# Two-layer trunk: top-k sparse attention with convolution branch, then spatial gating

A Trainium2 kernel in Tile, and a series of changes to it. Each change is traced through the code, then its result is given.

The kernel splits activations and weights into a high and a low F32R part and projects with three TensorE matmuls per contraction tile, accumulating in tagged PSUM banks. Layer 0 scores keys with an indexer, finds a per-row threshold by search in `topk`, turns it into an additive bias in `mask`, and runs attention block by block in `attend`. While attention runs, the generator `self.side` is advanced by `BEFORE` steps up front and by `FILL` credits per round, so that the remaining projections of `ATTN_TILES` and the first output tiles share TensorE with the logits and transposes. Logit rows live in `S`, whose scores are no longer needed after `mask`, and weights rotate through one-slot tags. Tracked tile dependencies and slot releases order the engines, and TensorE keeps program order inside the `manual_schedule` block.

## The inputs

The reference program's inputs, by name, type and shape:

~~~text
x_prompt: float32 [1, 1024, 1024]
x_sample: float32 [1, 64, 1024]
cache_a_k: float32 [1, 1, 512, 2, 64]
cache_a_v: float32 [1, 1, 512, 2, 64]
cache_a_kidx: float32 [1, 1, 512, 64]
state_b_conv: float32 [1, 1, 2, 512]
c_prompt: float32 [1, 1024]
c_sample: float32 [1, 1024]
ada_w: float32 [2, 1024, 3072]
ada_b: float32 [2, 3072]
norm_g: float32 [2, 1024]
ev_w_in: float32 [1, 1024, 3912]
ev_conv_w: float32 [1, 3, 512]
ev_w_out: float32 [1, 1024, 1024]
od_w_in: float32 [1, 1024, 3072]
od_ws: float32 [1, 8, 128, 128]
od_bs: float32 [1, 8, 128]
od_ln_g: float32 [1, 1024]
od_ln_b: float32 [1, 1024]
od_w_out: float32 [1, 1024, 1024]
final_g: float32 [1024]
~~~

## The kernel

This version passes the check below. Parts that the changes do not touch are left out, as marked.

~~~python
from contextlib import ExitStack, contextmanager
from itertools import chain
import numpy as np
import concourse.bass as bass
import concourse.tile as tile
from concourse import mybir
F32 = mybir.dt.float32
F32R = mybir.dt.float32r
BF = mybir.dt.bfloat16
I32 = mybir.dt.int32
AF = mybir.ActivationFunctionType
OP = mybir.AluOpType
PSUM = bass.MemoryType.PSUM
P = 128
D = 1024
KT = D // P
SEQ = 1024
DEC = 64
PAST = 512
TC = SEQ + 64
SO = SEQ
NBLK = SEQ // P
NS = PAST + DEC
TOPK_P = 256
TOPK_S = NS // 4
EPS = 1e-6
NEG = -3.0e38
MASK = -1.0e30
CHUNKS = ((0, 364), (364, 728), (728, TC))
OUT_CHUNKS = ((0, 448), (448, 832), (832, TC))
NCH = 3
CW = 448
def pieces(w):
    return [*range(0, w - P, P), w - P]
QI, KIWI, GA, K_, V_, Q_, GC, XIN, GB, GZ = range(10)
ATTN_TILES = [(Q_, 1), (Q_, 2), (Q_, 3), (GB, 0), (GB, 1), (GB, 2), (GA, 0), (GB, 3), (GA, 1), (GA, 2), (GA, 3)]
def even_tiles():
    col = {QI: 1280, KIWI: 1792, GA: 768, K_: 512, V_: 640, Q_: 0, GC: 2376, XIN: 2888, GB: 1864, GZ: 3400}
    order = [(QI, 0), (QI, 1), (QI, 2), (QI, 3), (KIWI, 0), (Q_, 0)] + [(GZ, c) for c in range(NGZ)]
    order += [(K_, 0), (V_, 0)]
    for c in range(4):
        order += [(GZ, c)] * (c >= NGZ) + [(GC, c), (XIN, c)]
    order += ATTN_TILES
    tiles = [(k, t, col[k] + t * P, 72 if k == KIWI else P) for k, t in order]
    return tiles
def odd_tiles():
    return ([("v", t, D + t * P) for t in range(KT)] + [("g", t, 2 * D + t * P) for t in range(KT)]
            + [("u", t, t * P) for t in range(KT)])
SBLK = list(range(2, NBLK)) + ["s"]
SW = [P * (b + 1) if b != "s" else NS for b in SBLK]
SOFF = [sum(SW[:i]) for i in range(len(SW))]
STOT = sum(SW)
NSB = len(SBLK)
ADA_EARLY = (0, 27)
NGZ = 1
WARM = (7, 3)
GROUPS = (((1, 2, 3, 6), 0, 0), ((4, 5), 1, 1), ((0,), 0, 1))
ACT_ROWS = sum((g[0] for g in GROUPS if g[2]), ())
COL = {j: n for n, j in enumerate(sum((g[0] for g in GROUPS), ()))}
SPANS = [slice(min(COL[j] for j in g[0]), max(COL[j] for j in g[0]) + 1) for g in GROUPS]
ORDER = [(0, 1, 2, 3, "s0", "s1", 6, "s2", "s3", 7, 5, 4)] + [(0, 7, 1, 6, 2, 5, 3, 4)] * 2 + [(0, 3, 1, 2, 4, 7, 5, 6)]
BEFORE = 459
FILL = (2.9, 5.0, 5.5, 6.0, 3.6)
LEAD, LAG = 4, 2
OUT_KTS = (4, 5, 6, 7, 0, 1, 2, 3)
def cut(n):
    k = (n + 511) // 512
    return k, n // k
class Trunk:
    def __init__(self, tc, ins, outs):
        self.tc, self.nc = tc, tc.nc
        self.i, self.o = ins, outs
        self.tags = ["pj"]
        self.attending, self.turn = False, 0
    @contextmanager
    def pool(self, name, side="left"):
        with self.tc.tile_pool(name=name, bufs=1, side=side, reuse_waits="tile") as p:
            yield p
    def bank(self, tag, name):
        if tag == ("av" if self.attending else "lg"):
            self.turn += 1
            if self.turn % (2 if self.attending else 3) == 0:
                tag = "x"
        return self.ps.tile([P, 512], F32, tag=tag, name=name, bufs={"pj": 2, "lg": 2, "pt": 2, "av": 1, "x": 1}[tag])
    def load(self, dst, src):
        self.lastload = self.nc.sync.dma_start(dst, src).ins
    def constants(self):
        nc, c = self.nc, self.cons
        self.ident = c.tile([P, P], F32, name="ident")
        with self.pool("iota", "right") as ip:
            jp = ip.tile([P, P], I32, name="jp")
            nc.gpsimd.iota(jp, pattern=[[1, P]], base=0, channel_multiplier=-1)
            nc.vector.tensor_scalar(self.ident, jp, 0.0, None, op0=OP.is_equal)
        self.ones = c.tile([P, 1], F32, name="ones")
        nc.vector.memset(self.ones, 1.0)
        self.nhalf = c.tile([P, 4], F32, name="nhalf")
        nc.vector.memset(self.nhalf, -0.5)
        self.cs = c.tile([P, KT, 32], F32, name="cs")
        nc.vector.memset(self.cs, 0.0)
        self.ct = c.tile([P, KT, 2], F32, name="ct")
        self.adab = c.tile([P, 2, 24], F32, name="adab")
        self.ng = c.tile([P, 2, KT], F32, name="ng")
        self.fg = c.tile([P, KT], F32, name="fg")
        self.mod = [c.tile([P, 24, 2], F32, name=f"mod{l}") for l in range(2)]
        self.modA = [c.tile([P, KT, 2], F32, name=f"modA{l}") for l in range(2)]
        self.convw = c.tile([P, 4, 3], F32, name="convw")
    def mod_col(self, u, g):
        if u < 4:
            return (2 * u + g) if g < 2 else (8 + 2 * u + g - 2)
        return 16 + (u - 4) * 4 + g
    def ada_steps(self, l, u, raw, halt=False):
# ... lines 112 to 119 left out
        rows = self.small.tile([P, P], F32, tag="ada_rows", name="ada_rows", bufs=1)
# ... lines 121 to 136 left out
    def ada_late(self, pool):
        halves = []
        units = [(0, 4), (0, 5), *((1, u) for u in range(6))]
        def load(n):
            if n < 2 * len(units):
                l, u = units[n // 2]
                q = n % 2
                m = n % 6
                if m < 4:
                    halves.append(pool.tile([P, 4, 512], F32, tag=f"ada{m}", name="ada"))
                else:
                    halves.append(self.bo[:, :, (m - 4) * 512:(m - 3) * 512])
                self.load(halves[n], self.i["ada_w"][l, u, :, 4 * q:4 * q + 4, :])
# ... lines 150 to 152 left out
        for i, (l, u) in enumerate(units):
            for k, _ in enumerate(self.ada_steps(l, u, lambda kt: halves[2 * i + kt // 4][:, kt % 4, :])):
                yield
                if k == 3:
# ... lines 157 to 159 left out
    def pace(self, after, n):
        with self.tc.issue_after(after):
            for _ in range(n):
                next(self.side, None)
    def rstd(self, name, w, *accs):
        nc = self.nc
        pt = self.bank("pt", name)
        n = len(pieces(w))
        for j, o in enumerate(pieces(w)):
            for i, acc in enumerate(accs):
                nc.tensor.matmul(pt[:, w + j:w + j + 1], acc[:, o:o + P], self.ones, start=i == 0,
                                 stop=i == len(accs) - 1)
        r = self.small.tile([P, 4], F32, tag="rs", name="rs", bufs=3)
        nc.vector.tensor_scalar(r[:, 0:n], pt[:, w:w + n], 1.0 / D, EPS, op0=OP.mult, op1=OP.add)
        nc.gpsimd.tensor_tensor(r[:, 0:n], r[:, 0:n], self.nhalf[:, 0:n], op=OP.pow)
        for j, o in enumerate(pieces(w)):
            nc.tensor.transpose(pt[:, o:o + P], r[:, j:j + 1].to_broadcast([P, P]), self.ident)
        return pt[:, 0:w]
    def weights(self, src, lo_eng="pool", pair=None):
        nc = self.nc
        pool, n = self.wslots.pop(0)
        self.wslots.append((pool, n))
        raw = pool.tile([P, KT, P], F32, tag=f"raw{n}", name="w_raw")
        self.load(raw, src)
        return self.weight_parts(raw, lo_eng, pair or (pool, n))
    def weight_parts(self, raw, lo_eng, place):
        nc = self.nc
        pool, n = place
        hi = pool.tile([P, KT, P], F32R, tag=f"whi{n}", name="w_hi")
        lo = pool.tile([P, KT, P], F32R, tag=f"wlo{n}", name="w_lo")
        nc.scalar.activation(hi, raw, AF.Copy)
        (nc.gpsimd if lo_eng == "pool" else nc.vector).tensor_sub(lo, raw, hi)
        return hi, lo
    def product(self, ps, w, c0, c1, kts=range(KT)):
        hi, lo = w
        mms = [(wt, at, kt) for kt in kts for wt, at in ((hi, self.ah), (hi, self.al), (lo, self.ah))]
        for n, (wt, at, kt) in enumerate(mms):
            last = self.nc.tensor.matmul(ps, wt[:, kt, :], at[:, kt, c0:c1], start=n == 0, stop=n == len(mms) - 1)
        return last.ins
    def steps(self, w, evac, chunks=range(NCH), n=2, tag=None):
        hi, lo = w
        k = 0
        for c in chunks:
            a, b = CHUNKS[c]
            if tag is None:
                self.tags = self.tags[1:] + self.tags[:1]
            ps = self.bank(tag or self.tags[-1], "pj")[:, 0:b - a]
            for kt in range(KT):
                for i, (wt, at) in enumerate(((hi, self.ah), (hi, self.al), (lo, self.ah))):
                    if k and k % n == 0:
                        yield
                    k += 1
                    self.nc.tensor.matmul(ps, wt[:, kt, :], at[:, kt, a:b], start=kt == 0 and i == 0,
                                          stop=kt == KT - 1 and i == 2)
            evac(c, ps)
    def project(self, w, evac, chunks=range(NCH)):
        for c in chunks:
            self.tags = self.tags[1:] + self.tags[:1]
            a, b = CHUNKS[c]
            ps = self.bank(self.tags[-1], "pj")[:, 0:b - a]
            last = self.product(ps, w, a, b)
            evac(c, ps)
        return last
    def split(self, hi, lo, src, lo_eng=None):
        self.nc.scalar.activation(hi, src, AF.Copy)
        (lo_eng or self.nc.vector).tensor_sub(lo, src, hi)
    def startup(self, sp):
        nc = self.nc
        x = [sp.tile([P, TC], F32, name=f"x{kt}") for kt in range(KT)]
# ... lines 229 to 233 left out
        raws = [sp.tile([P, KT, 512], F32, name=f"ada{u}") for u in range(4)]
        wraw = [pool.tile([P, KT, P], F32, tag=f"raw{m}", name="w_raw") for pool, m in self.wslots]
        def w_load(a, b):
            for n in range(2):
                self.load(wraw[n][:, a:b, :], self.i["w0"][n, :, a:b, :])
# ... lines 239 to 244 left out
        acc = sp.tile([P, TC], F32, name="acc0")
        for kt in range(KT):
            sq = acc if kt == 0 else sp.tile([P, TC], F32, tag="hf0", name="sq0", bufs=2)
# ... lines 248 to 252 left out
        def part(kt, ns=(0, 1), between=()):
            for i, (wi, at) in enumerate(((0, self.ah), (1, self.ah), (0, self.al))):
                if i == 1:
                    for _ in between:
                        pass
                for n in ns:
                    for c, (a, b) in enumerate(CHUNKS):
                        nc.tensor.matmul(first[n][c][:, 0:b - a], ws[n][wi][:, kt, :], at[:, kt, a:b],
                                         start=kt == 0 and i == 0, stop=kt == KT - 1 and i == 2)
        def scale(kt, spans=((0, TC),)):
            for a, b in spans:
                nc.vector.tensor_mul(x[kt][:, a:b], x[kt][:, a:b], acc[:, a:b])
        def h(kt):
            hf = sp.tile([P, TC], F32, tag="hf0", name="hf0", bufs=2)
            for j, (a, b) in enumerate(((0, SEQ), (SEQ, TC))):
                sc, sh = self.modA[0][:, kt, j:j + 1], self.mod[0][:, kt, j:j + 1]
                nc.gpsimd.tensor_scalar(hf[:, a:b], x[kt][:, a:b], sc, sh, op0=OP.mult, op1=OP.add)
                nc.scalar.activation(self.ah[:, kt, a:b], x[kt][:, a:b], AF.Identity, scale=sc, bias=sh)
            nc.vector.tensor_sub(self.al[:, kt, :], hf, self.ah[:, kt, :])
        with self.tc.manual_schedule(engines={mybir.EngineType.PE, mybir.EngineType.DVE, mybir.EngineType.Pool,
                                              mybir.EngineType.Activation}):
            def warm(kt, n):
                pt = self.bank("av", "warm")
                for _ in range(n):
                    nc.tensor.matmul(pt[:, 0:256], self.ident, x[kt][:, 0:256], start=True, stop=True)
            warm(5, WARM[0])
            rs = []
            for c, tag in enumerate(("pj", "pj", "pt")):
# ... lines 281 to 285 left out
                r = self.small.tile([P, 4], F32, tag="rs", name="rs", bufs=3)
# ... lines 287 to 300 left out
            for n, (pool, m) in enumerate(self.wslots):
                ws.append([pool.tile([P, KT, P], F32R, tag=f"w{p}{m}", name=f"w_{p}") for p in ("hi", "lo")])
            def w_split(n, a, b, eng):
                hi, lo = ws[n]
                nc.scalar.activation(hi[:, a:b, :], wraw[n][:, a:b, :], AF.Copy)
                eng.tensor_sub(lo[:, a:b, :], wraw[n][:, a:b, :], hi[:, a:b, :])
# ... lines 307 to 335 left out
    def q_stack(self, pool, src, c0, w):
        nc = self.nc
        st = pool.tile([P, 8, P], F32R, tag="qst", name="qst", bufs=2)
        s = st[:, :, 0:w] if w == P else st.rearrange("p h c -> p (h c)")[:, 0:8 * w].rearrange("p (h c) -> p h c", c=w)
        s = s.rearrange("p (t e) c -> p t e c", e=2)
        ev, od = src[0:64, :, c0:c0 + w], src[64:P, :, c0:c0 + w]
        nc.scalar.activation(s[0:64, :, 0, :], ev, AF.Copy)
        nc.gpsimd.tensor_sub(s[64:P, :, 0, :], ev, s[0:64, :, 0, :])
        nc.scalar.activation(s[64:P, :, 1, :], od, AF.Copy)
        nc.gpsimd.tensor_sub(s[0:64, :, 1, :], od, s[64:P, :, 1, :])
        return s
    def score_block(self, pool, n, lhs, nheads, kh, kl, wcol, out):
        nc = self.nc
        k, w = cut(n)
        for h in range(nheads):
            for c in range(k):
# ... lines 352 to 355 left out
                r = pool.tile([P, 512], F32, tag="rel", name="rel", bufs=3)
# ... lines 357 to 363 left out
    def scores(self, pool):
        nc = self.nc
        kiw = self.kiw
        wi = pool.tile([P, NBLK, 8], F32, name="wi")
# ... lines 368 to 374 left out
        wis = pool.tile([P, 4], F32, name="wis")
# ... lines 376 to 378 left out
        kd = [pool.tile([P, TC], F32R, name=f"kd{i}") for i in range(2)]
# ... lines 380 to 383 left out
        raw = pool.tile([P, 512], F32, tag="rel", name="ckis", bufs=3)
        self.load(raw, self.i["cki"])
        ks = [pool.tile([P, NS], F32R, name=f"ks{i}") for i in range(2)]
# ... lines 387 to 389 left out
        for j, b in enumerate(SBLK):
# ... lines 391 to 396 left out
            else:
# ... lines 398 to 401 left out
                for c in range(2):
                    s = slice(o + c * w, o + (c + 1) * w)
                    other = pool.tile([P, 512], F32, tag="rel", name="other", bufs=3)
# ... lines 405 to 407 left out
    def topk(self, pool):
        nc = self.nc
        V = nc.vector
        def t(name, w=NSB):
            return pool.tile([P, w], F32, name=name)
        kk = [TOPK_P] * (NSB - 1) + [TOPK_S]
        steps, upper = 23, 7
        cv, sgn, T, kneg = (self.keep.tile([P, NSB], F32, name=n) for n in ("cv", "sgn", "T", "kneg"))
# ... lines 416 to 427 left out
        junks = [pool.tile([P, SEQ], BF, name=f"junk{i}") for i in range(2)]
# ... lines 429 to 431 left out
        def span(j):
            return slice(SOFF[j], SOFF[j] + SW[j])
        def col(v, j):
            return v[:, COL[j]:COL[j] + 1]
        def smaller(j, thr):
            V.tensor_scalar(junks[0][:, 0:SW[j]], self.S[:, span(j)], thr, 0.0, op0=OP.is_lt, op1=OP.add,
                            accum_out=col(cv, j))
# ... lines 439 to 453 left out
        def count(n, first):
            rows, *acts = GROUPS[n]
            act = acts[not first]
            for j in rows:
                if not act:
                    smaller(j, col(cand, j))
                else:
                    nc.scalar.activation(junks[1][:, 0:SW[j]], self.S[:, span(j)], AF.Sign, scale=-1.0,
                                         bias=col(cand, j), accum_out=col(cv, j))
            p = SPANS[n]
            V.tensor_tensor(m[:, p], cv[:, p], (lima if act else limd)[:, p], op=OP.is_le)
        for i in range(len(exps) + steps):
            for n, p in enumerate(SPANS):
                count(n, i < len(exps) + upper)
                if i < len(exps):
                    f, nxt = exps[i], (*exps, 1.0)[i + 1]
                    V.tensor_scalar(g[:, p], m[:, p], nxt - nxt / f, nxt / f, op0=OP.mult, op1=OP.add)
                    V.tensor_mul(cand[:, p], cand[:, p], g[:, p])
                    if i == len(exps) - 1:
                        w = p.stop - p.start
                        V.tensor_tensor(step[:, :, p], cand[:, None, p].to_broadcast([P, steps, w]),
                                        lad[:, :, None].to_broadcast([P, steps, w]), op=OP.mult)
                        V.tensor_add(cand[:, p], cand[:, p], step[:, 0, p])
                    continue
                s = i - len(exps)
                last = s == steps - 1
                V.scalar_tensor_tensor(g[:, p], m[:, p], -1.0 if last else -0.5, step[:, s, p],
                                       op0=OP.add, op1=OP.mult)
                V.tensor_add(T[:, p] if last else cand[:, p], cand[:, p], g[:, p])
        V.tensor_add(cand, T, step[:, steps - 1, :])
        for j in range(NSB):
            if j in ACT_ROWS:
                smaller(j, col(cand, j))
            else:
                nc.gpsimd.memset(col(cv, j), float(SW[j]))
        V.tensor_tensor(m, cv, limd, op=OP.is_le)
        V.tensor_sub(cand, cand, T)
        V.tensor_mul(cand, cand, m)
        V.tensor_add(T, T, cand)
        V.tensor_mul(T, T, flag)
        V.tensor_mul(T, T, sgn)
    def mask(self, j):
        V = self.nc.vector
        n = SW[j]
        sl = self.S[:, SOFF[j]:SOFF[j] + n]
        bi = self.bias[:, SOFF[j]:SOFF[j] + n]
        p = slice(COL[j], COL[j] + 1)
        thr, c = self.T[:, p], self.cv[:, p]
        cum = self.cum[:, 0:n]
        self.nc.scalar.activation(sl, sl, AF.Copy, scale=self.sgn[:, p])
        V.tensor_scalar(bi, sl, thr, self.kneg[:, p], op0=OP.is_gt, op1=OP.add, accum_out=c)
        V.tensor_scalar(bi, sl, thr, None, op0=OP.is_equal)
        V.tensor_tensor_scan(cum, self.ones.to_broadcast([P, n]), bi, c, OP.mult, OP.add)
        V.scalar_tensor_tensor(bi, cum, 0.0, bi, op0=OP.is_gt, op1=OP.mult)
        V.scalar_tensor_tensor(bi, sl, thr, bi, op0=OP.is_lt, op1=OP.add)
        self.masked = V.tensor_scalar(bi, bi, MASK, None, op0=OP.mult).ins
    def sample(self, it):
        return it[1] == "s"
    def chunks(self, it):
        return [(e, c) for e in range(1 if self.sample(it) else 2) for c in range(cut(self.keys_of(it))[0])]
    def groups(self, it):
        step = 4 if self.sample(it) else 2
        n = (self.keys_of(it) + P - 1) // P
        return [range(j, min(j + step, n)) for j in range(0, n, step)]
    def keys_of(self, it):
        return NS if self.sample(it) else P * (it[1] + 1)
    def logits(self, it, e, c):
        nc = self.nc
        t, b = it
        n = self.keys_of(it)
        k, w = cut(n)
        if self.sample(it):
            lhs, keys, bias = self.both[t], self.kc, self.bias[:, SOFF[-1]:SOFF[-1] + n]
        else:
            lhs, keys = self.st[t % 2][e][:, b * P:(b + 1) * P], self.kp
            bias = self.corner[:, 256 - n:256] if b < 2 else self.bias[:, SOFF[b - 2]:SOFF[b - 2] + n]
        if c == 0:
            o = self.live[it, e][0]
            self.p[it, e] = self.S[:, o:o + n], self.small.tile([P, 4], F32, tag="sm", name="sm", bufs=8)
        p, st = self.p[it, e]
        s = slice(c * w, (c + 1) * w)
        pt = self.bank("lg", "logit_ps")
        for i in range(2):
            nc.tensor.matmul(pt[:, 0:w], lhs, keys[i][:, t // 2, s], start=i == 0, stop=i == 1)
        nc.vector.tensor_tensor_reduce(out=p[:, s], in0=pt[:, 0:w], in1=bias[:, s], scale=-0.125,
                                       scalar=st[:, c - 1:c] if c else 3.0e38, op0=OP.add, op1=OP.min,
                                       accum_out=st[:, c:c + 1])
        if c == k - 1:
            nc.scalar.activation(p, p, AF.Exp, scale=-1.0, bias=st[:, c:c + 1], accum_out=st[:, 2:3])
            nc.vector.reciprocal(st[:, 3:4], st[:, 2:3])
            nc.gpsimd.tensor_scalar(p, p, st[:, 3:4], 0.5, op0=OP.mult, op1=OP.mult)
    def transposes(self, pool, it, js):
        nc = self.nc
        n = self.keys_of(it)
        ps = [self.p[it, e][0] for e in range(1 if self.sample(it) else 2)]
        m = len(ps) * P
        pt = self.bank("pt", "p_ps")
        hi = pool.tile([P, 512], F32R, tag="pth", name="pth", bufs=3)
        lo = pool.tile([P, 512], F32R, tag="ptl", name="ptl", bufs=3)
        full = [j for j in js if (j + 1) * P <= n]
        for part in (full, [j for j in js if j not in full]):
            if not part:
                continue
# ... lines 557 to 584 left out
    def keys_values(self, pool, kt, vt):
# ... lines 586 to 599 left out
        raw = pool.tile([P, 512], F32, tag="ckr", name="cvr", bufs=1)
# ... lines 601 to 608 left out
    def exact_queries(self, dst, t, a, b, step):
        nc = self.nc
        for a in range(a, b, step):
            s = slice(a, a + step)
            for e in range(2):
                x, h, l = self.q[64 * e:64 * e + 64, t, s], slice(64 * e, 64 * e + 64), slice(64 - 64 * e, P - 64 * e)
                d = dst(e)
                nc.scalar.activation(d[h, s] if step > DEC else d[h], x, AF.Copy)
                nc.gpsimd.tensor_sub(d[l, s] if step > DEC else d[l], x, d[h, s] if step > DEC else d[h])
    def queries(self, pool, t):
        if t == 1:
            self.st.append([pool.tile([P, 2 * NS], F32R, tag=f"kc{e}", name=f"st{e}")[:, 0:SEQ] for e in range(2)])
        self.exact_queries(lambda e: self.st[t % 2][e], t, 0, SEQ, 512)
    def sample_keys(self, pool):
        for g in range(2):
            raw = pool.tile([P, PAST], F32, tag="pth", name="ckr", bufs=3)
            self.load(raw, self.i["ck"][g])
            self.split(self.kc[0][:, g, 0:PAST], self.kc[1][:, g, 0:PAST], raw, self.nc.gpsimd)
            for i in range(2):
                self.nc.scalar.activation(self.kc[i][:, g, PAST:NS], self.kp[i][:, g, SO:SO + DEC], AF.Copy)
    def room(self, x):
        it, e, c = x
        if c == 0:
            n, o = self.keys_of(it), 0
            for a, b in sorted(self.live.values()):
                if a - o >= n:
                    break
                o = max(o, b)
            if o + n > STOT:
                return False
            self.live[it, e] = o, o + n
        return True
    def both_parts(self, pool, t):
        q = self.both[t] = (self.small if t % 2 else pool).tile([P, P], F32R, tag="ada_rows" if t % 2 else "qs",
                                                                 name="qs", bufs=1)
        self.exact_queries(lambda e: q[:, e * DEC:(e + 1) * DEC], t, SO, SO + DEC, DEC)
    def attend(self, pool, through, half):
# ... lines 646 to 652 left out
        for it in reversed(items):
            due = min(due, first[it] - LEAD + 0.75)
            for x in reversed(self.chunks(it)):
                due -= 0.75
                ahead.insert(0, (due, it, *x))
        for t in range(2):
            self.both_parts(pool, t)
        waiting = []
        credit = 0.0
        for g in range(int(ahead[0][0]), len(slots) + LAG):
            if 0 <= g < len(slots):
                it, js = slots[g]
                assert not ahead or ahead[0][1] != it
                waiting.append((it, js, self.transposes(pool, it, js)))
                for e in range(2):
                    if (it, e) in self.live:
                        a, b = self.live.pop((it, e))
                        a = b - self.keys_of(it) + (js[-1] + 1) * P
                        if a < b:
                            self.live[it, e] = a, b
                if js[0] == 0 and it in ((0, ORDER[0][-3]), (1, ORDER[1][3]), (2, ORDER[2][3])):
                    self.queries(pool, it[0] + 1)
            while ahead and ahead[0][0] <= g and self.room(ahead[0][1:]):
                _, it, e, c = ahead.pop(0)
                self.logits(it, e, c)
                if self.sample(it) and c == 1 and it[0] < 2:
                    self.both_parts(pool, it[0] + 2)
                self.last = not ahead or ahead[0][1][0] == 3 and not self.sample(ahead[0][1])
            credit += FILL[-1 if self.halved else pair[min(max(g, 0), len(slots) - 1)]]
            while credit >= 1:
                credit -= 1
                next(self.side, None)
            if waiting and (len(waiting) > LAG or g >= len(slots)):
                it, js, parts = waiting.pop(0)
                self.weighted(pool, it, js, parts)
                if (js[-1] + 1) * P >= self.keys_of(it):
                    if it[1] == ORDER[it[0]][-1]:
                        through(it[0])
                    elif it == (3, ORDER[3][3]):
                        half()
    def conv(self, pool, c, gc, z):
        nc = self.nc
        G = nc.gpsimd
        G.memset(z[:, 0:2], 0.0)
        G.tensor_copy(z[:, 2 + SEQ:4 + SEQ], self.hist[:, c, :])
        G.tensor_mul(z[:, 2:2 + SEQ], z[:, 2:2 + SEQ], gc[:, 0:SEQ])
        G.tensor_mul(z[:, 4 + SO:4 + TC], z[:, 4 + SO:4 + TC], gc[:, SO:TC])
        G.tensor_copy(self.tail[:, c, 0, :], z[:, SEQ:SEQ + 2])
        G.tensor_copy(self.tail[:, c, 1, :], z[:, TC + 2:TC + 4])
        w = self.convw[:, c, :]
        for o, n, d in ((0, 512, 0), (512, 512, 0), (SO, DEC, 2)):
            s = slice(o, o + n)
            y, a = gc[:, s], pool.tile([P, 512], F32, tag="tap", name="tap", bufs=1)[:, 0:n]
# ... lines 706 to 710 left out
    def layer0(self):
        nc = self.nc
        names = {(kind, t): n for n, (kind, t, _, _) in enumerate(even_tiles())}
        w0 = self.i["w0"]
        def cols(c):
            return slice(*CHUNKS[c])
        def into(dst, f=AF.Copy):
            def evac(c, ps):
                nc.scalar.activation(dst[:, cols(c)], ps, f)
            return evac
        def into_z(z):
            def evac(c, ps):
                a, b = CHUNKS[c]
                for d, e in ((a, min(b, SEQ)), (SEQ, b)):
                    if d < e:
                        o = 2 if d < SEQ else 4
                        nc.scalar.activation(z[:, o + d:o + e], ps[:, d - a:e - a], AF.Copy)
            return evac
        order = iter(names)
        ahead = []
        self.wo = []
        def fetch():
            key = next(order, None)
            if key:
                ahead.append((key, self.weights(w0[names[key]])))
                return ahead[-1][1]
            self.wo.append(self.weights(self.i["wo0"][len(self.wo)]))
        def take(kind, t):
            n = [key for key, _ in ahead].index((kind, t))
            return ahead.pop(n)[1]
        def do(kind, t, evac):
            w = take(kind, t)
            fetch()
            return self.project(w, evac)
        with ExitStack() as es:
# ... lines 746 to 750 left out
            self.bias = mid.tile([P, STOT], BF, name="bias")
            self.corner = mid.tile([P, 256], BF, name="corner")
            self.q = self.qi = mid.tile([P, 4, TC], F32, name="q")
            self.S = mid.tile([P, STOT], F32, name="S")
            self.bo = mid.tile([P, 4, TC], F32, name="bo")
            nc.gpsimd.memset(self.corner, 0.0)
            nc.gpsimd.memset(self.corner[0:64, 192:256], MASK)
            with self.pool("index", "right") as ix:
                for q in range(4):
                    ix.tile([P, 4, 512], F32, tag=f"ada{q}", name="ada_place")
                self.kiw = ix.tile([P, TC], F32, name="kiw")
# ... lines 762 to 772 left out
                def zs():
                    for c in range(NGZ):
                        fetch()
                        yield from self.steps(take(GZ, c), into(self.bo[:, c, :], AF.Silu), n=1, tag="pt")
                        yield
# ... lines 778 to 782 left out
            self.kp = [kv.tile([P, 2, TC], F32R, name=f"kp{i}") for i in range(2)]
            self.vs = kv.tile([P, 13, 2, P], F32R, name="vs")
            self.keep = kv
            with self.pool("search", "right") as se:
                def pair():
                    return (se.tile([P, TC], F32, tag="gc", name="gc"),
                            se.tile([P, TC + 4], F32, tag="z", name="z"))
                self.topk(se)
                se.tile([P, 512], F32, tag="tap", name="place", bufs=1)
                kt, vt = pair()
                self.wslots.append((se, 2))
                hist = se.tile([P, 4, 2], F32, name="hist")
                self.load(hist, self.i["hist"])
                self.hist = hist
                self.tail = se.tile([P, 4, 2, 2], F32, name="tail")
# ... lines 798 to 804 left out
                for c in range(4):
                    if c >= NGZ:
                        do(GZ, c, into(self.bo[:, c, :], AF.Silu))
                    gc, z = pair()
                    do(GC, c, into(gc))
                    do(XIN, c, into_z(z))
# ... lines 811 to 814 left out
            with self.pool("attn", "right") as ap:
                self.at = 0
                self.cum = ap.tile([P, 2 * TC], BF, tag="ga", name="cum")
                self.kc = [ap.tile([P, 2 * NS], F32R, tag=f"kc{i}", name=f"kc{i}").rearrange("p (g n) -> p g n", g=2)
                           for i in range(2)]
                st = ap.tile([P, 2 * SEQ], F32R, tag="sta", name="st")
                self.st = [[st[:, e * SEQ:(e + 1) * SEQ] for e in range(2)]]
                def gate_b(t):
                    def evac(c, ps):
                        nc.vector.tensor_mul(self.bo[:, t, cols(c)], self.bo[:, t, cols(c)], ps)
                    return evac
                ga = {}
                def gate_a(t):
                    def evac(c, ps):
                        if c == 0:
                            ga[t] = (ap.tile([P, TC], F32, tag="ga", name="ga") if t < 3 else
                                     ap.tile([P, 2 * SEQ], F32, tag="sta", name="ga")[:, 0:TC])
                        g = ga[t][:, cols(c)]
                        nc.scalar.activation(g, ps, AF.Tanh, scale=0.5)
                        nc.vector.scalar_tensor_tensor(g, g, 1.0, ps, op0=OP.add, op1=OP.mult)
                    return evac
                evacs = {Q_: lambda t: into(self.q[:, t, :]), GB: gate_b, GA: gate_a}
                left = list(ATTN_TILES)
                self.done = 0
                def tiles():
                    while left:
                        kind, t = left[0]
                        while kind == GA and not (self.last if t == 3 else self.done >= t):
                            yield
                        key, w = ahead.pop(0)
                        assert key == (kind, t)
                        fetch()
                        yield from self.steps(w, evacs[kind](t), n=1)
                        left.pop(0)
                        yield
                self.side = tiles()
                def gate(t, a, b, eng):
                    while (GA, t) in left:
                        next(self.side)
                    q = self.q[:, t, a:b]
                    eng.tensor_mul(q, q, ga[t][:, a:b])
                def through(t):
                    if t < 3:
                        gate(t, 0, TC, nc.gpsimd)
                    else:
                        for c in range(1, NCH):
                            gate(t, *OUT_CHUNKS[c], nc.vector)
                    self.done = t + 1
                def half():
                    gate(3, *OUT_CHUNKS[0], nc.vector)
                    self.halved = True
                self.halved = False
                self.p, self.both, self.live, self.last = {}, {}, {}, False
                self.side = chain(tiles(), self.early_out(fetch))
                self.tags = ["pj", "pj", "lg", "lg", "lg"]
                with self.tc.manual_schedule(engines={mybir.EngineType.PE}):
                    for j in range(NSB):
                        self.mask(j)
                    for _ in range(BEFORE):
                        next(self.side)
                    self.attending, self.tags = True, ["pj"]
                    self.queries(ap, 0)
                    self.sample_keys(ap)
                    self.attend(ap, through, half)
                for _ in self.side:
                    pass
# ... lines 881 to 884 left out
    def spans(self, c):
        a, b = OUT_CHUNKS[c]
        m = min(max(SEQ - a, 0), b - a)
        return [(j, d, e) for j, (d, e) in enumerate(((0, m), (m, b - a))) if d < e]
    def out_split(self, c, k):
        s = slice(*OUT_CHUNKS[c])
        self.split(self.ah[:, k, s], self.al[:, k, s], (self.q if k < 4 else self.bo)[:, k % 4, s])
    def early_out(self, fetch):
        while not self.halved:
            yield
        while len(self.wo) < 2:
            fetch()
        ws = self.wo
        a, b = OUT_CHUNKS[0]
        self.early = [self.bank("pj", "op") for _ in range(2)]
        for n in range(KT + 2):
            if n < KT:
                self.out_split(0, OUT_KTS[n])
            if n > 1:
                k = OUT_KTS[n - 2]
                for t in range(2):
                    for i, (wt, at) in enumerate(((0, self.ah), (0, self.al), (1, self.ah))):
                        self.nc.tensor.matmul(self.early[t][:, 0:b - a], ws[t][wt][:, k, :], at[:, k, a:b],
                                              start=n == 2 and i == 0, stop=n == KT + 1 and i == 2)
                        yield
    def out_projection(self, l, ws, after):
# ... lines 911 to 913 left out
        for c in range(NCH):
# ... lines 915 to 917 left out
            acc = self.tmp.tile([P, CW], F32, tag="acc", name="acc", bufs=2)[:, 0:w]
            for t in range(KT):
# ... lines 920 to 929 left out
                else:
                    sq = self.tmp.tile([P, CW], F32, tag="hf1", name="sq", bufs=2)[:, 0:w]
# ... lines 932 to 938 left out
    def h1(self, c, rb):
# ... lines 940 to 942 left out
        for kt in range(KT):
            t = self.tmp.tile([P, CW], F32, tag="t1", name="t1", bufs=2)[:, 0:w]
            hf = self.tmp.tile([P, CW], F32, tag="hf1", name="hf1", bufs=2)[:, 0:w]
# ... lines 946 to 951 left out
    def final(self, c, rb):
        nc = self.nc
        x = self.xc[c]
        for kt in range(KT):
            nc.vector.scalar_tensor_tensor(x[:, kt, :], x[:, kt, :], self.fg[:, kt:kt + 1], rb,
                                           op0=OP.mult, op1=OP.mult)
            if kt % 2 and c == NCH - 1:
                self.load(self.o["y"][:, kt - 1:kt + 1, slice(*OUT_CHUNKS[c])], x[:, kt - 1:kt + 1, :])
        if c < NCH - 1:
            self.load(self.o["y"][:, :, slice(*OUT_CHUNKS[c])], x)
    def layernorm(self, n, pool):
# ... lines 963 to 965 left out
        st = self.small.tile([P, 2, 6], F32, tag="bn", name="bn", bufs=2)
        mv = self.small.tile([P, 4], F32, tag="mv", name="mv", bufs=2)
# ... lines 968 to 975 left out
    def spatial(self, g):
# ... lines 977 to 985 left out
        for a in range(2):
            s = self.big.tile([P, 512], F32, tag="sgu", name="sgu", bufs=1)
# ... lines 988 to 990 left out
        s = self.small.tile([P, DEC], F32, tag="sgus", name="sgus", bufs=2)
        nc.vector.tensor_add(s, ps[:, 0:DEC], self.bs[:, g, 0:DEC])
        nc.vector.tensor_mul(gs[:, g, SO:SO + DEC], gs[:, g, SO:SO + DEC], s)
    def layer1(self):
# ... lines 995 to 997 left out
        with ExitStack() as es:
            gp = es.enter_context(self.pool("gates", "right"))
            self.gs = gs = gp.tile([P, KT, TC], F32, name="gs")
            with ExitStack() as e2:
                b = e2.enter_context(self.pool("sgu", "right"))
                self.vtok = b.tile([P, NBLK + 1, D], F32, name="vtok")
                with self.pool("ln", "right") as lp:
                    self.lng, self.lnb = lp.tile([P, D], F32, name="lng"), lp.tile([P, D], F32, name="lnb")
                    self.load(self.lng, i["ln_g"].partition_broadcast(P))
                    self.load(self.lnb, i["ln_b"].partition_broadcast(P))
                    def gelu(t):
                        def evac(c, ps):
                            nc.scalar.activation(gs[:, t, slice(*CHUNKS[c])], ps, AF.Gelu_apprx_tanh)
                        return evac
# ... lines 1012 to 1033 left out
                self.wm = b.tile([P, KT, P], F32, name="wm")
                self.bs = b.tile([P, KT, P], F32, name="bs")
# ... lines 1036 to 1041 left out
                    def evac(c, ps):
                        nc.scalar.activation(gs[:, t, slice(*CHUNKS[c])], ps, AF.Silu)
# ... lines 1044 to 1047 left out
            for t in range(KT):
                w = self.weights(w1[2 * KT + t])
                def evac(c, ps):
                    s = slice(*CHUNKS[c])
                    u = self.tmp.tile([P, CW], F32, tag="t1", name="u", bufs=2)[:, 0:s.stop - s.start]
                    nc.scalar.activation(u, ps, AF.Gelu_apprx_tanh)
                    nc.vector.tensor_mul(gs[:, t, s], gs[:, t, s], u)
                self.project(w, evac)
            ws = [self.weights(i["wo1"][t], "pool", (wp, t) if t < 6 else None) for t in range(KT)]
            for chunk in OUT_CHUNKS:
                s = slice(*chunk)
                for t in range(KT):
                    self.split(self.ah[:, t, s], self.al[:, t, s], gs[:, t, s])
            self.out_projection(1, ws, self.final)
    def run(self):
        with ExitStack() as es:
            self.ps = es.enter_context(self.tc.tile_pool(name="ps", bufs=1, space=PSUM))
            self.cons = es.enter_context(self.pool("cons"))
            self.small = self.cons
            acts = es.enter_context(self.pool("acts"))
            self.ah = acts.tile([P, KT, TC], F32R, name="ah")
            self.al = acts.tile([P, KT, TC], F32R, name="al")
# ... lines 1070 to 1075 left out
            xc = {c: xp.tile([P, KT, OUT_CHUNKS[c][1] - OUT_CHUNKS[c][0]], F32, name=f"x{c}") for c in (2, 0, 1)}
            self.xc = [xc[c] for c in range(NCH)]
            self.load(self.xc[0], self.i["x"][:, :, slice(*OUT_CHUNKS[0])])
            with self.pool("wo") as wp:
                ws = self.wo + [self.weights(self.i["wo0"][t], "dve", (wp, t)) for t in range(2, KT)]
                with self.tc.issue_after(self.lastload):
                    for c in range(1, NCH):
                        self.load(self.xc[c], self.i["x"][:, :, slice(*OUT_CHUNKS[c])])
                self.out_projection(0, ws, self.h1)
            self.layer1()
def kernel(**inputs):
    import concourse.bacc as _bacc
    from concourse.bass_utils import run_bass_kernel_spmd as _run
    a = {n: np.asarray(v) for n, v in inputs.items()}
    f = np.float32
    def wtiles(w, spans):
        out = np.zeros((len(spans), P, w.shape[0] // P, P), f)
        for n, (c0, cw) in enumerate(spans):
            out[n, :, :, :cw] = w[:, c0:c0 + cw].reshape(-1, P, cw).transpose(1, 0, 2)
        return out
    def feat(v):
        return np.ascontiguousarray(v.reshape(-1, P).T)
    x = np.zeros((TC, D), f)
    x[:SEQ] = a["x_prompt"][0]
    x[SO:SO + DEC] = a["x_sample"][0]
    adaw = np.empty((2, 6, P, KT, 512), f)
# ... lines 1102 to 1133 left out
    ai = {n: nc.dram_tensor(f"in_{n}", v.shape, F32, kind="ExternalInput").ap() for n, v in ins.items()}
    ao = {n: nc.dram_tensor(f"out_{n}", s, F32, kind="ExternalOutput").ap() for n, s in outs.items()}
# ... lines 1136 to 1144 left out
    def c_(t, *lead):
        return np.ascontiguousarray(t).reshape(*lead, *t.shape)
# ... lines 1147 to 1149 left out
~~~

## The check

Each version is built for the chip and then run in the instruction-level simulator with its race detector on. The run must end, and the outputs must be finite and agree with the reference within bounds. A version can fail by a data race (a PSUM bank conflict among them), a semaphore race, a deadlock, NaN or inf, wrong values, a read of memory that it has not written, or a refusal by the build. The simulator fills memory that was never written with NaN and refuses most reads of bytes that still belong to an earlier tile. Tile gives a tile its slot at its first write; tiles of one tag take their slots in the order in which the code first writes them, while other ready work may be reordered; a deadlock over slots is found when the kernel is built.

## Change 1, to the kernel above

~~~diff
--- before.py
+++ after.py
@@ -59,8 +59,8 @@
 COL = {j: n for n, j in enumerate(sum((g[0] for g in GROUPS), ()))}
 SPANS = [slice(min(COL[j] for j in g[0]), max(COL[j] for j in g[0]) + 1) for g in GROUPS]
 ORDER = [(0, 1, 2, 3, "s0", "s1", 6, "s2", "s3", 7, 5, 4)] + [(0, 7, 1, 6, 2, 5, 3, 4)] * 2 + [(0, 3, 1, 2, 4, 7, 5, 6)]
-BEFORE = 459
-FILL = (2.9, 5.0, 5.5, 6.0, 3.6)
+BEFORE = 360
+FILL = (5.2, 5.5, 5.5, 5.6, 3.6)
 LEAD, LAG = 4, 2
 OUT_KTS = (4, 5, 6, 7, 0, 1, 2, 3)
 def cut(n):
@@ -491,22 +491,24 @@
         V.tensor_mul(cand, cand, m)
         V.tensor_add(T, T, cand)
         V.tensor_mul(T, T, flag)
-        V.tensor_mul(T, T, sgn)
+        V.scalar_tensor_tensor(T, T, -1.0, sgn, op0=OP.mult, op1=OP.mult)
     def mask(self, j):
-        V = self.nc.vector
+        nc = self.nc
+        V, A = nc.vector, nc.scalar
         n = SW[j]
         sl = self.S[:, SOFF[j]:SOFF[j] + n]
         bi = self.bias[:, SOFF[j]:SOFF[j] + n]
         p = slice(COL[j], COL[j] + 1)
-        thr, c = self.T[:, p], self.cv[:, p]
-        cum = self.cum[:, 0:n]
-        self.nc.scalar.activation(sl, sl, AF.Copy, scale=self.sgn[:, p])
-        V.tensor_scalar(bi, sl, thr, self.kneg[:, p], op0=OP.is_gt, op1=OP.add, accum_out=c)
-        V.tensor_scalar(bi, sl, thr, None, op0=OP.is_equal)
-        V.tensor_tensor_scan(cum, self.ones.to_broadcast([P, n]), bi, c, OP.mult, OP.add)
-        V.scalar_tensor_tensor(bi, cum, 0.0, bi, op0=OP.is_gt, op1=OP.mult)
-        V.scalar_tensor_tensor(bi, sl, thr, bi, op0=OP.is_lt, op1=OP.add)
-        self.masked = V.tensor_scalar(bi, bi, MASK, None, op0=OP.mult).ins
+        c = self.cv[:, p]
+        cum = self.cum[:, j % 2 * SEQ:j % 2 * SEQ + n]
+        sums = self.small.tile([P, 4], F32, tag="sm", name="sums", bufs=8)
+        A.activation(bi, sl, AF.Sign, scale=self.sgn[:, p], bias=self.T[:, p], accum_out=sums[:, 0:1])
+        A.activation(cum, bi, AF.Square, accum_out=sums[:, 1:2])
+        V.tensor_add(c, sums[:, 0:1], sums[:, 1:2])
+        V.tensor_scalar(c, c, 0.5, self.kneg[:, p], op0=OP.mult, op1=OP.add)
+        V.tensor_tensor_scan(cum, self.ones.to_broadcast([P, n]), cum, c, OP.add, OP.subtract)
+        V.scalar_tensor_tensor(bi, cum, 0.0, bi, op0=OP.is_gt, op1=OP.is_gt)
+        A.activation(bi, bi, AF.Copy, scale=MASK)
     def sample(self, it):
         return it[1] == "s"
     def chunks(self, it):
@@ -888,7 +890,8 @@
         return [(j, d, e) for j, (d, e) in enumerate(((0, m), (m, b - a))) if d < e]
     def out_split(self, c, k):
         s = slice(*OUT_CHUNKS[c])
-        self.split(self.ah[:, k, s], self.al[:, k, s], (self.q if k < 4 else self.bo)[:, k % 4, s])
+        self.split(self.ah[:, k, s], self.al[:, k, s], (self.q if k < 4 else self.bo)[:, k % 4, s],
+                   self.nc.gpsimd if k != 3 else None)
     def early_out(self, fetch):
         while not self.halved:
             yield
@@ -1076,8 +1079,12 @@
             xc = {c: xp.tile([P, KT, OUT_CHUNKS[c][1] - OUT_CHUNKS[c][0]], F32, name=f"x{c}") for c in (2, 0, 1)}
             self.xc = [xc[c] for c in range(NCH)]
             self.load(self.xc[0], self.i["x"][:, :, slice(*OUT_CHUNKS[0])])
-            with self.pool("wo") as wp:
-                ws = self.wo + [self.weights(self.i["wo0"][t], "dve", (wp, t)) for t in range(2, KT)]
+            with self.pool("wo", "right") as wp:
+                for t in (2, 6, 7, 3, 4, 5):
+                    for x in ("hi", "lo"):
+                        wp.tile([P, KT, P], F32R, tag=f"w{x}{t}", name="place")
+                ws = self.wo + [self.weights(self.i["wo0"][t], "dve" if t > 2 else "pool", (wp, t))
+                                for t in range(2, KT)]
                 with self.tc.issue_after(self.lastload):
                     for c in range(1, NCH):
                         self.load(self.xc[c], self.i["x"][:, :, slice(*OUT_CHUNKS[c])])
~~~

The change rewrites `mask` around three ScalarE activations with `T` negated, resets `BEFORE` and `FILL`, moves most `out_split` subtractions to GpSimd, and puts pool `wo` on the right with placeholder tiles. Two things are to be checked: whether `mask` still gives `MASK` to exactly the keys below the threshold and the surplus ties, and whether the `wo` tiles get slots without a wait that cannot end.

`topk` now leaves `T` as minus the threshold, so the `AF.Sign` activation takes the sign of `sl * sgn - thr`. The Trainium skill's page "ScalarE: Activation LUTs" gives that affine one rounding, so only an exact tie yields 0. With G keys above and L below, `sums` holds G - L and G + L. Half their total is G, and `c` becomes G plus `kneg`, the old scan's seed.

The scan forms 1 + state - square, which rises by one at ties only. The last comparison sets (cum > 0) against -1, 0 or 1: a key below gives 1, a key above 0, and a tie 1 only past the quota. Those ones become `MASK`. The `cum` halves end at column 2048 of 2176.

The twelve `place` tiles are never written, so they take no slot. Each tag from `whi2` to `wlo7` gets one written tile. A `raw` tile is read only by the copy and subtraction in `weight_parts`, so its slot returns without any output matmul. No slot wait there depends on `out_projection`.

Verdict: it passes the check.

Result: the version passed the check.

## Change 2, to the kernel above

~~~diff
--- before.py
+++ after.py
@@ -58,9 +58,9 @@
 ACT_ROWS = sum((g[0] for g in GROUPS if g[2]), ())
 COL = {j: n for n, j in enumerate(sum((g[0] for g in GROUPS), ()))}
 SPANS = [slice(min(COL[j] for j in g[0]), max(COL[j] for j in g[0]) + 1) for g in GROUPS]
-ORDER = [(0, 1, 2, 3, "s0", "s1", 6, "s2", "s3", 7, 5, 4)] + [(0, 7, 1, 6, 2, 5, 3, 4)] * 2 + [(0, 3, 1, 2, 4, 7, 5, 6)]
+ORDER = [(0, 1, 2, 3, 4, "s0", "s1", "s2", "s3", 5, 6, 7)] + [(7, 0, 6, 1, 5, 2, 4, 3)] * 2 + [(3, 0, 2, 1, 4, 7, 5, 6)]
 BEFORE = 459
-FILL = (2.9, 5.0, 5.5, 6.0, 3.6)
+FILL = (3.7, 3.7, 4.6, 5.6)
 LEAD, LAG = 4, 2
 OUT_KTS = (4, 5, 6, 7, 0, 1, 2, 3)
 def cut(n):
@@ -528,7 +528,8 @@
             lhs, keys = self.st[t % 2][e][:, b * P:(b + 1) * P], self.kp
             bias = self.corner[:, 256 - n:256] if b < 2 else self.bias[:, SOFF[b - 2]:SOFF[b - 2] + n]
         if c == 0:
-            o = self.live[it, e][0]
+            o = self.at if self.at + n <= STOT else 0
+            self.at = o + n
             self.p[it, e] = self.S[:, o:o + n], self.small.tile([P, 4], F32, tag="sm", name="sm", bufs=8)
         p, st = self.p[it, e]
         s = slice(c * w, (c + 1) * w)
~~~

The change reorders the attention blocks, shortens `FILL` to four entries, and places each logits row in `S` by a wrapping cursor `self.at` instead of by `self.live`. Two things are to be checked: whether no row is placed over one in `S` that `transposes` has still to read, and whether `queries` fills each `self.st` entry after its old readers and before its new ones.

`self.at` hands out columns of `S` in queue order and wraps at `STOT` = 4800. In each round the transposes of `slots[g]` come before any `logits` and read keys up to `(js[-1] + 1) * P`. Walking the cursor with the `due` recurrence, the tightest lap is block (2, 7), e = 1, in round 44, at columns 1024 to 2048. Block (1, 4), e = 0, lies at 1536 to 2176. Its groups in slots 43 and 44 have read keys 0 to 511, which are columns 1536 to 2047, and the rest is untouched. Every other lap also ends inside keys already read, and `room` can only delay a row.

`queries(1)` runs at the first group of (0, 5), slot 17. The old `kc` tiles are last read by the `s` entries in round 10, and (1, 7) reads the new entry in round 22. `queries(2)` at slot 37 falls between rounds 20 and 42, and `queries(3)` at slot 57 between rounds 41 and 62. Their `q` slices are complete after 216 of the 459 steps.

Verdict: it passes the check.

Result: the version passed the check.

## Change 3, on top of change 1

~~~diff
--- before.py
+++ after.py
@@ -33,7 +33,7 @@
 def pieces(w):
     return [*range(0, w - P, P), w - P]
 QI, KIWI, GA, K_, V_, Q_, GC, XIN, GB, GZ = range(10)
-ATTN_TILES = [(Q_, 1), (Q_, 2), (Q_, 3), (GB, 0), (GB, 1), (GB, 2), (GA, 0), (GB, 3), (GA, 1), (GA, 2), (GA, 3)]
+ATTN_TILES = [(GB, 0), (GB, 1), (Q_, 1), (Q_, 2), (Q_, 3), (GB, 2), (GA, 0), (GB, 3), (GA, 1), (GA, 2), (GA, 3)]
 def even_tiles():
     col = {QI: 1280, KIWI: 1792, GA: 768, K_: 512, V_: 640, Q_: 0, GC: 2376, XIN: 2888, GB: 1864, GZ: 3400}
     order = [(QI, 0), (QI, 1), (QI, 2), (QI, 3), (KIWI, 0), (Q_, 0)] + [(GZ, c) for c in range(NGZ)]
@@ -891,7 +891,7 @@
     def out_split(self, c, k):
         s = slice(*OUT_CHUNKS[c])
         self.split(self.ah[:, k, s], self.al[:, k, s], (self.q if k < 4 else self.bo)[:, k % 4, s],
-                   self.nc.gpsimd if k != 3 else None)
+                   self.nc.gpsimd if k >= 4 else None)
     def early_out(self, fetch):
         while not self.halved:
             yield
@@ -1079,12 +1079,8 @@
             xc = {c: xp.tile([P, KT, OUT_CHUNKS[c][1] - OUT_CHUNKS[c][0]], F32, name=f"x{c}") for c in (2, 0, 1)}
             self.xc = [xc[c] for c in range(NCH)]
             self.load(self.xc[0], self.i["x"][:, :, slice(*OUT_CHUNKS[0])])
-            with self.pool("wo", "right") as wp:
-                for t in (2, 6, 7, 3, 4, 5):
-                    for x in ("hi", "lo"):
-                        wp.tile([P, KT, P], F32R, tag=f"w{x}{t}", name="place")
-                ws = self.wo + [self.weights(self.i["wo0"][t], "dve" if t > 2 else "pool", (wp, t))
-                                for t in range(2, KT)]
+            with self.pool("wo") as wp:
+                ws = self.wo + [self.weights(self.i["wo0"][t], "dve", (wp, t)) for t in range(len(self.wo), KT)]
                 with self.tc.issue_after(self.lastload):
                     for c in range(1, NCH):
                         self.load(self.xc[c], self.i["x"][:, :, slice(*OUT_CHUNKS[c])])
~~~

The change projects `(GB, 0)` and `(GB, 1)` ahead of the `Q_` tiles, moves three more `out_split` subtractions to VectorE, and returns pool `wo` to the left without placeholders, starting at `len(self.wo)`. Two things are to be checked: whether every `q` slice that `both_parts` and `queries` read is projected by then, and whether the `wo` weights get slots and each output tile's weights appear once.

Each tile in `tiles()` is three chunks of 24 matmuls, one per `next`, and its 72nd `next` also calls the last `evac` and pops `left`. `BEFORE` is 360, exactly five tiles: `(GB, 0)`, `(GB, 1)`, `(Q_, 1)`, `(Q_, 2)`, `(Q_, 3)`. Step 360 therefore writes columns 728 to `TC` of `q[:, 3]`, the sample columns included. `self.queries(ap, 0)` and `attend`, which makes the other `queries` calls and every `both_parts` call, come after that loop. `fetch` takes its keys from `even_tiles`, which appends the same list, so `assert key == (kind, t)` holds.

`fetch` appends `self.i["wo0"][len(self.wo)]`, so the entries of `self.wo` are output tiles 0, 1 and so on in order, and `early_out` fills it to two. `range(len(self.wo), KT)` continues at the next index, so `ws` names each of the eight tiles once. In `wp` every tag carries one tile, and `raw` slots are freed by the copy and the subtraction in `weight_parts` alone. No allocation waits for an output matmul.

Verdict: it passes the check.

Result: the version passed the check.

## Change 4, to the kernel above

~~~diff
--- before.py
+++ after.py
@@ -491,9 +491,10 @@
         V.tensor_mul(cand, cand, m)
         V.tensor_add(T, T, cand)
         V.tensor_mul(T, T, flag)
-        V.tensor_mul(T, T, sgn)
+        V.scalar_tensor_tensor(T, T, -1.0, sgn, op0=OP.mult, op1=OP.mult)
     def mask(self, j):
-        V = self.nc.vector
+        nc = self.nc
+        V, A = nc.vector, nc.scalar
         n = SW[j]
         sl = self.S[:, SOFF[j]:SOFF[j] + n]
         bi = self.bias[:, SOFF[j]:SOFF[j] + n]
~~~

The change multiplies the final threshold `T` by -1 as well as by `sgn`, and binds the names `nc` and `A` in `mask`. Two things are to be checked: whether the `thr` that `mask` takes from `T` has the sign that its comparisons with the scaled `sl` need, and whether the in-place `scalar_tensor_tensor` on `T` completes before `mask` reads it.

`mask` rescales `sl` by `sgn` and compares it with `thr`, which is `self.T[:, p]`, in three lines: `is_gt` for the count, `is_equal` for ties and `is_lt` for the keys to drop. The diff alters none of them, while `T` now ends as minus the product with `sgn`.

Where a row's threshold is +t, the cut moves to -t, so keys between the two are kept although the quota is 256, or 144 for the sample block. The excess in `c` cannot remove them, because `V.scalar_tensor_tensor(bi, cum, 0.0, bi, ...)` drops only ties. Where the threshold is -t, the cut moves up to t and keys that belong to the selection receive `MASK`.

The in-place product and the reads in `mask` are ordered. The Trainium skill's page "VectorE: DVE Perf Modes" says a same-engine read after write needs a semaphore, and the tracked tile `T` gets one. The names `nc` and `A` do nothing. `logits` then adds this bias for blocks 2 to 7 and for the samples, so attention runs over the wrong keys and its outputs are wrong.

Verdict: it gives wrong values.

Result: the version gave wrong values.

~~~text
output 0 (1, 1024, 1024): relative error 3.130e-02 (under 2e-2 is asked for); farthest at (0, 563, 736): -0.5964952111244202 for -3.742940664291382
output 1 (1, 64, 1024): relative error 2.077e-01 (under 2e-2 is asked for); farthest at (0, 28, 383): -8.598752975463867 for 0.7146504521369934
output 2 (1, 1, 1024, 2, 64): relative error 4.381e-07 (under 2e-2 is asked for); farthest at (0, 0, 291, 1, 12): 2.1808838844299316 for 2.1808810234069824
output 3 (1, 1, 1024, 2, 64): relative error 4.287e-07 (under 2e-2 is asked for); farthest at (0, 0, 777, 1, 41): -2.5056045055389404 for -2.5056018829345703
output 4 (1, 1, 1024, 64): relative error 4.458e-07 (under 2e-2 is asked for); farthest at (0, 0, 135, 3): -2.0073161125183105 for -2.0073187351226807
[cut]
~~~

## Change 5, on top of change 1

~~~diff
--- before.py
+++ after.py
@@ -33,7 +33,7 @@
 def pieces(w):
     return [*range(0, w - P, P), w - P]
 QI, KIWI, GA, K_, V_, Q_, GC, XIN, GB, GZ = range(10)
-ATTN_TILES = [(Q_, 1), (Q_, 2), (Q_, 3), (GB, 0), (GB, 1), (GB, 2), (GA, 0), (GB, 3), (GA, 1), (GA, 2), (GA, 3)]
+ATTN_TILES = [(GB, 0), (GB, 1), (Q_, 1), (Q_, 2), (Q_, 3), (GB, 2), (GA, 0), (GB, 3), (GA, 1), (GA, 2), (GA, 3)]
 def even_tiles():
     col = {QI: 1280, KIWI: 1792, GA: 768, K_: 512, V_: 640, Q_: 0, GC: 2376, XIN: 2888, GB: 1864, GZ: 3400}
     order = [(QI, 0), (QI, 1), (QI, 2), (QI, 3), (KIWI, 0), (Q_, 0)] + [(GZ, c) for c in range(NGZ)]
@@ -175,18 +175,17 @@
         for j, o in enumerate(pieces(w)):
             nc.tensor.transpose(pt[:, o:o + P], r[:, j:j + 1].to_broadcast([P, P]), self.ident)
         return pt[:, 0:w]
-    def weights(self, src, lo_eng="pool", pair=None):
+    def weights(self, src, lo_eng="pool", pair=None, place=None):
         nc = self.nc
         pool, n = self.wslots.pop(0)
         self.wslots.append((pool, n))
         raw = pool.tile([P, KT, P], F32, tag=f"raw{n}", name="w_raw")
         self.load(raw, src)
-        return self.weight_parts(raw, lo_eng, pair or (pool, n))
-    def weight_parts(self, raw, lo_eng, place):
-        nc = self.nc
-        pool, n = place
-        hi = pool.tile([P, KT, P], F32R, tag=f"whi{n}", name="w_hi")
-        lo = pool.tile([P, KT, P], F32R, tag=f"wlo{n}", name="w_lo")
+        return self.weight_parts(raw, lo_eng, pair or (pool, n), place)
+    def weight_parts(self, raw, lo_eng, pair, place=None):
+        nc = self.nc
+        pool, n = pair
+        hi, lo = place or [pool.tile([P, KT, P], F32R, tag=f"w{x}{n}", name=f"w_{x}") for x in ("hi", "lo")]
         nc.scalar.activation(hi, raw, AF.Copy)
         (nc.gpsimd if lo_eng == "pool" else nc.vector).tensor_sub(lo, raw, hi)
         return hi, lo
~~~

The change projects `(GB, 0)` and `(GB, 1)` ahead of the `Q_` tiles and gives `weights` and `weight_parts` an optional `place` that replaces their own `hi` and `lo` tiles. Two things are to be checked: whether `BEFORE` steps complete every `Q_` tile that `both_parts` and `queries` go on to read, and whether every `weight_parts` call still allocates the same `whi` and `wlo` tags.

`steps` with n=1 yields between matmuls, so a tile of 3 x 8 x 3 = 72 matmuls takes 72 calls of `next`. The third `evac` falls in the last of them. `BEFORE` is 360 = 5 x 72, and the new first five entries end with `(Q_, 1)`, `(Q_, 2)` and `(Q_, 3)`. Their evacuations into `self.q` are traced before `self.queries(ap, 0)` and before `attend`, so the reads of `both_parts` and `queries` follow the writes in program order and get tracked dependencies. `(GB, 2)` is sixth, and its evacuations write only `bo[:, 2]`, which `early_out` splits after the whole of `tiles()` in the chain.

`weights` hands `pair or (pool, n)` to `weight_parts` together with `place`, which defaults to None. No printed caller passes `place`, so the list on the right of `or` is evaluated. With x running over "hi" and "lo", `f"w{x}{n}"` spells `whi` and `wlo` followed by n, in that order and from the same pool. Shapes, dtypes and one-slot tags equal those of the version it starts from, so the slot rotation is unchanged.

Verdict: it passes the check.

Result: the version passed the check.

## Change 6, to the kernel above

~~~diff
--- before.py
+++ after.py
@@ -823,13 +823,15 @@
                     def evac(c, ps):
                         nc.vector.tensor_mul(self.bo[:, t, cols(c)], self.bo[:, t, cols(c)], ps)
                     return evac
-                ga = {}
+                ga = []
                 def gate_a(t):
                     def evac(c, ps):
                         if c == 0:
-                            ga[t] = (ap.tile([P, TC], F32, tag="ga", name="ga") if t < 3 else
-                                     ap.tile([P, 2 * SEQ], F32, tag="sta", name="ga")[:, 0:TC])
-                        g = ga[t][:, cols(c)]
+                            ga[:] = [ap.tile([P, TC], F32, tag="ga", name="ga")]
+                        if c == 0:
+                            ga[:] = [ap.tile([P, TC], F32, tag="ga", name="ga") if t < 3 else
+                                     ap.tile([P, 2 * SEQ], F32, tag="sta", name="ga")[:, 0:TC]]
+                        g = ga[0][:, cols(c)]
                         nc.scalar.activation(g, ps, AF.Tanh, scale=0.5)
                         nc.vector.scalar_tensor_tensor(g, g, 1.0, ps, op0=OP.add, op1=OP.mult)
                     return evac
@@ -852,7 +854,7 @@
                     while (GA, t) in left:
                         next(self.side)
                     q = self.q[:, t, a:b]
-                    eng.tensor_mul(q, q, ga[t][:, a:b])
+                    eng.tensor_mul(q, q, ga[0][:, a:b])
                 def through(t):
                     if t < 3:
                         gate(t, 0, TC, nc.gpsimd)
~~~

The change keeps the gate tile in a one-entry list `ga` instead of a dictionary keyed by `t`, and makes an extra tile of tag `ga` at each first chunk. Two things are to be checked: whether `ga[0]` is still the tile of `t` when `gate(t)` reads it, and whether the extra, unwritten tile leaves the slot of tag `ga` available to the tiles that follow.

`(GA, 1)` and `(GA, 2)` start only once `self.done` reaches t, so for t = 0 and 1 the list still holds the right tile when `gate(t)` reads it. `(GA, 3)` waits for `self.last` instead, which turns true as soon as the next queued chunk belongs to a block of t = 3. By the `due` recurrence that is in round 61, no later than `(GA, 2)`, which starts in round 50, can end. Between `through(1)` and `through(2)` the blocks of t = 2 pass 1+4+1+4+2+3+2+3 = 20 groups, one per round. At 5.0 to 6.0 credits that is 100 to 120 steps. `(GA, 2)` takes 72, which leaves 28 to 48 for `(GA, 3)`.

Its first chunk ends at step 24, and that `evac` replaces `ga[0]` by the tile of tag `sta`. `gate(2, 0, TC, nc.gpsimd)` then reads columns 0 to 1088 of it, but columns 728 to 1088 are written only at step 72. Those bytes still belong to `st`, the earlier tile of that tag, and the read is refused. A chip would multiply by the wrong gate and by old queries.

The extra `ga` tile is never written, takes no slot and blocks nothing.

Verdict: it reads memory that it has not written, or goes out of bounds.

Result: the version read memory that it had not written, or went out of bounds.

~~~text
RuntimeError: Attempt to read data for sbuf tensor ga_6406 (id: 535) accessed memory that's potentially conflicting with
  - st_3877 (line 820, 
~~~

## Change 7, on top of change 3

~~~diff
--- before.py
+++ after.py
@@ -59,8 +59,8 @@
 COL = {j: n for n, j in enumerate(sum((g[0] for g in GROUPS), ()))}
 SPANS = [slice(min(COL[j] for j in g[0]), max(COL[j] for j in g[0]) + 1) for g in GROUPS]
 ORDER = [(0, 1, 2, 3, "s0", "s1", 6, "s2", "s3", 7, 5, 4)] + [(0, 7, 1, 6, 2, 5, 3, 4)] * 2 + [(0, 3, 1, 2, 4, 7, 5, 6)]
-BEFORE = 360
-FILL = (5.2, 5.5, 5.5, 5.6, 3.6)
+BEFORE = 459
+FILL = (2.9, 5.0, 5.5, 6.0, 3.6)
 LEAD, LAG = 4, 2
 OUT_KTS = (4, 5, 6, 7, 0, 1, 2, 3)
 def cut(n):
@@ -890,8 +890,7 @@
         return [(j, d, e) for j, (d, e) in enumerate(((0, m), (m, b - a))) if d < e]
     def out_split(self, c, k):
         s = slice(*OUT_CHUNKS[c])
-        self.split(self.ah[:, k, s], self.al[:, k, s], (self.q if k < 4 else self.bo)[:, k % 4, s],
-                   self.nc.gpsimd if k >= 4 else None)
+        self.split(self.ah[:, k, s], self.al[:, k, s], (self.q if k < 4 else self.bo)[:, k % 4, s])
     def early_out(self, fetch):
         while not self.halved:
             yield
@@ -1080,7 +1079,7 @@
             self.xc = [xc[c] for c in range(NCH)]
             self.load(self.xc[0], self.i["x"][:, :, slice(*OUT_CHUNKS[0])])
             with self.pool("wo") as wp:
-                ws = self.wo + [self.weights(self.i["wo0"][t], "dve", (wp, t)) for t in range(len(self.wo), KT)]
+                ws = self.wo + [self.weights(self.i["wo0"][t], "dve", (wp, t)) for t in range(2, KT)]
                 with self.tc.issue_after(self.lastload):
                     for c in range(1, NCH):
                         self.load(self.xc[c], self.i["x"][:, :, slice(*OUT_CHUNKS[c])])
~~~

The change sets `BEFORE` to 459 with matching `FILL`, returns all `out_split` subtractions to VectorE, and starts the remaining output weights at 2 instead of `len(self.wo)`. Two things are to be checked: whether the `(GA, 0)` evacuation that now precedes attention can take tag `ga` once `mask` has finished with `cum`, and whether `self.wo` holds exactly two entries when `ws` is built.

`BEFORE` = 459 is six tiles of 72 steps plus 27. The six are `(GB, 0)`, `(GB, 1)`, the three `Q_` tiles and `(GB, 2)`, so all of `q` is projected before `queries`. The 24th of the 27 steps ends chunk 0 of `(GA, 0)`, which `self.done` = 0 admits, and its `AF.Tanh` is the first write of a new tile of tag `ga`. `self.cum` holds that slot. The seven `mask` calls, all its users, are traced before the steps and run on ScalarE and VectorE without any matmul. The slot is released when they finish, and none of them waits on a later matmul.

`fetch` adds to `self.wo` only after `order` is used up, and it is called once for each tile taken, whatever the order of `ATTN_TILES`. `early_out` fills the list to at least two. The kernel above passes with the same calls and `range(2, KT)`, where a third entry would shift every later output weight by one, so the length is two. `ws` therefore holds tiles 0 to 7 once each.

Verdict: it passes the check.

Result: the version passed the check.
